# A change to a kernel

A Trainium2 kernel in raw Bass. Each change is traced through the code before it is run; then its result is given, and at the end why.

## The inputs

From the reference program:

~~~python
D_MODEL = 1024
BATCH = 1
SEQ = 256
DEPTH = 2
CHUNK = 64
HEAD_DIM = 64
ROT_DIM = HEAD_DIM // 4
ROPE_THETA = 500000.0
N_HEADS_A = 6
N_HEADS_B = 5
N_HEADS_C = 5
WIDTH_A = N_HEADS_A * HEAD_DIM
WIDTH_B = N_HEADS_B * HEAD_DIM
WIDTH_C = N_HEADS_C * HEAD_DIM
MIX_WIDTH = WIDTH_A + WIDTH_B + WIDTH_C
IDX_HEADS = 8
IDX_DIM = 64
TOPK_MAX = 256
PREV_CHUNKS = 8
BAND = (PREV_CHUNKS + 1) * CHUNK
REL_CLIP = 128
Q_BLOCK = 128
N_BRANCH = 3
FFN_HIDDEN = -(-8 * D_MODEL // (3 * 256)) * 256
RMS_EPS = 1e-6
FORGET_BIAS_LO = 2.0
FORGET_BIAS_HI = 6.0
SPLIT_SIZES = (WIDTH_A, WIDTH_A, WIDTH_A, IDX_HEADS * IDX_DIM, IDX_DIM, IDX_HEADS,
               3 * WIDTH_B, 3 * WIDTH_C, N_HEADS_C, N_BRANCH * D_MODEL)
IN_WIDTH = sum(SPLIT_SIZES)
N_MIXERS = 2
MOBA_HEADS = 16
MOBA_BLOCK = 256
MOBA_TOPK = 3
MOBA_Q_CHUNK = 32
DIL_GROUPS = ((128, 1), (512, 4), (2048, 16))
DIL_HEADS_PER_GROUP = 4
DIL_HEADS = DIL_HEADS_PER_GROUP * len(DIL_GROUPS)
DIL_BLOCK = 128
def setup_inputs(seed=0):
    out = dict(first_inputs(seed))
    for name, value in second_inputs(seed + 1).items():
        if name != "x":
            out[name + "_2"] = value
    return out
def setup_inputs(seed=0):
    import zlib
    import numpy as np
    out = dict(_drawn_inputs(seed))
    spreads = {}
    factors = {'ada_b': 3.32, 'norm1_g': 3.155}
    for name, (base, spread) in spreads.items():
        noise = np.random.default_rng([zlib.crc32(name.encode()), seed]).standard_normal(out[name].shape)
        drawn = base * np.exp(spread * noise) if base else spread * noise
        out[name] = __import__('jax').numpy.asarray(drawn.astype(out[name].dtype))
    for name, factor in factors.items():
        out[name] = (out[name] * factor).astype(out[name].dtype)
    return out
~~~

## The kernel

This version passes the check below. Parts that the changes do not touch are left out, as marked.

~~~python
from contextlib import ExitStack
import numpy as np
import concourse.bass as bass
from concourse import mybir
F32 = mybir.dt.float32
F32R = mybir.dt.float32r
I32 = mybir.dt.int32
ALU = mybir.AluOpType
ACT = mybir.ActivationFunctionType
AX_X = mybir.AxisListType.X
P = 128
S = 256
NT = S // P
D = 1024
KT = D // P
CW = 512
DEPTH = 2
DH = 64
# ... lines 19 to 21 left out
DFF = 4096
# ... lines 23 to 26 left out
ALPHA = (2.0 * DEPTH) ** 0.25
# ... lines 28 to 86 left out
    at, cols = {}, 0
    for name, a in parts:
        at[name] = (cols, cols + a.shape[1])
# ... lines 90 to 93 left out
        self.sem, self.name, self.known, self.new = sem, name, book[0], book[1]
        self.count = 0
    def mark(self, event):
        self.count += 1
        self.new[self.name, event] = self.count
        return 1
    def at(self, event):
        return self.known[self.name, event] if self.known else 1
# ... lines 102 to 104 left out
    pair = [0]
    def chunk(key, src, row0, ktiles, col0, ncols, steps=None):
# ... lines 107 to 111 left out
            u["tiles"] = [[(k0 + i, i)] for i in range(n)] if steps is None else steps[k0 // UNIT_K]
# ... lines 113 to 116 left out
    def vec(name, src, col0, ncols=CW):
# ... lines 118 to 125 left out
        return dict(key=("ada", l, c), kind="ada", units=units)
# ... lines 127 to 186 left out
        late = [ada(l, 8), ada(l, 9)] if l == 0 else []
# ... lines 188 to 191 left out
        for cc in range(D // CW):
# ... lines 193 to 197 left out
        for cc in range(D // CW):
# ... lines 199 to 217 left out
        for cc in range(1 if l + 1 < DEPTH else 0, D // CW):
# ... lines 219 to 221 left out
        heads = (MOBA_H, DIL_H)[i]
# ... lines 223 to 226 left out
        for cc in range(2):
# ... lines 228 to 231 left out
        for cc in range(2):
# ... lines 233 to 236 left out
    for kind in ("ada", "w"):
        for n, u in enumerate(u for u in stream if u["kind"] == kind):
            u["index"] = n
    last = {}
# ... lines 241 to 243 left out
        last[place] = c["key"]
# ... lines 245 to 253 left out
    kind = "MD"[i]
# ... lines 255 to 258 left out
def program(nc, ctx, dram, out, cat, book):
    chunks, stream = plan()
    by_key = {c["key"]: c for c in chunks}
# ... lines 262 to 285 left out
    X, _ = place("x_rows", [P, NT, D])
    O, _ = place("o_rows", [P, NT, D])
    HT, _ = place("turned", [P, KT + 1, 2, S], F32R)
    RAW, _ = place("raw_units", [P, NR, UNIT_K, CW])
    HI_, _ = place("hi_units", [P, NH, UNIT_K, CW], F32R)
    LO, _ = place("lo_units", [P, NH, UNIT_K, CW], F32R)
    VEC, _ = place("row_vectors", [P, NV, CW])
    PROJ, union = place("proj_rows", [P, NT, PROJ_W])
    GATES, gates_at = place("gate_rows", [P, NT, 3 * D])
    ADA_G, _ = place("ada_units", [P, NG, UNIT_K, CW], at=gates_at)
    AT, _ = place("turned_wide", [P, DFF // P, 2, S], F32R, at=union)
    TG, _ = place("ffn_tanh", [P, 2, NT, CW], at=union + FFN // P * 2 * S * 4)
    RT, _ = place("mlp_relu", [P, 2, NT, CW], at=union + DFF // P * 2 * S * 4)
    one_end = union + max(FFN // P * 2 * S * 4 + 2 * NT * CW * 4, NT * (PROJ_W + 3 * D) * 4)
    MOD, mod_at = place("mod_rows", [P, 6 * D], at=-(-one_end // 64) * 64)
    free_at = [mod_at]
    def in_mod(name, shape):
        t, at = place(name, shape, at=free_at[0])
# ... lines 304 to 306 left out
    QKT = in_mod("qk_turned", [P, 2, 2 * S])
# ... lines 308 to 311 left out
    QKV, _ = place("qkv_rows", [P, NT, 3 * D], at=union)
    RTMP, _ = place("rotary_tmp", [P, 2, CW], at=union + DFF // P * 2 * S * 4)
# ... lines 314 to 317 left out
    SM, _ = place("scores", [P, 3, 3 * P])
    PT, pt_at = place("probs_turned", [P, 2, 3 * P])
    MB, _ = place("bias_masks", [P, HB, S])
    CM, cm_at = place("forget_masks", [P, HC, 3 * P])
    ADA_M, _ = place("ada_units_2", [P, NC, UNIT_K, CW], at=pt_at)
    assert pt_at + NC * UNIT_K * CW * 4 <= cm_at + HC * 3 * P * 4
    n_const = cat["eps"][1]
    CON, _ = place("constants", [P, n_const])
    DILM, _ = place("dilated_masks", [P, 3, S], at=cm_at)
    SMALL, _ = place("small", [P, 420])
    SQ = SM[:, :, :].rearrange("p a b -> p (a b)")[:, 0:NT * CW].rearrange("p (t n) -> p t n", t=NT)
    POS, _ = place("positions_int", [P, NT], I32)
    RB, _ = place("rel_rows", [DEPTH * HB, 2 * REL + 1], at=cm_at)
    RE, _ = place("rel_extended", [DEPTH * HB, 3 * P], at=cm_at + 2048)
    assert max(top) <= nc.sbuf_usable_end, (max(top), nc.sbuf_usable_end)
    scratch = nc.dram_tensor("rel_scratch", [DEPTH * HB, 3 * P], F32)
    def con(name):
        a, b = cat[name]
        return CON[:, a:b]
# ... lines 337 to 345 left out
    MX, NM, RS, RR = (small(48) for _ in range(4))
    STAT = small(24)
    MV, RSTD, NMR = small(4), small(2), small(2)
# ... lines 349 to 355 stand in the diff
    N_SM = 3
    GATE_STEP = 2
    def sem(name):
# ... lines 359 to 371 left out
    vec_used = signal("vec_used")
    product = signal("product")
    drained = signal("drained")
# ... lines 375 to 377 left out
    rows = signal("rows")
    act_side = signal("act_side")
# ... lines 380 to 383 left out
    exped = signal("exped")
    p_in_psum = signal("p_in_psum")
    p_turned = signal("p_turned")
    p_turned_act = signal("p_turned_act")
    headed = signal("headed")
    head_out = signal("head_out")
    forget = signal("forget")
    chain = signal("chain")
# ... lines 392 to 407 left out
        if what in ("norm1_g", "norm2_g"):
            return drained, ("ada", ix[0], ix[1] + (2 if what == "norm1_g" else 8))
        if what in ("ada_b", "b_in", "b_gate"):
# ... lines 411 to 414 left out
    def _(sp):
# ... lines 416 to 418 left out
        for item in stream:
            if item["kind"] == "vec":
                n = item["index"]
                if n >= NV:
                    signal_, event = freed_by(vectors[n - NV])
# ... lines 424 to 434 left out
            if item["kind"] == "ada":
# ... lines 436 to 438 left out
                    sp.wait_ge(drained.sem, drained.at(("ffo", 0, 1)))
# ... lines 440 to 443 left out
                src = dram["ada_w"][l].rearrange("(p k) n -> p k n", p=P)[:, i * UNIT_K:(i + 1) * UNIT_K, c * CW:(c + 1) * CW]
                sp.dma_start(ada_raw(item), src).then_inc(ada_in[item["home"]][item["slot"]], 16)
            else:
                src, row0, n, col0, ncols = item["src"]
# ... lines 448 to 458 left out
                sp.wait_ge(vec_used.sem, vec_used.at(("ln_mlp_b", 1, 1)))
# ... lines 460 to 462 left out
    def _(pool):
        for u in (i for i in ring if i["kind"] == "w"):
            s, n, w = u["index"] % NH, u["n"], u["ncols"]
            pool.wait_ge(hi_ready.sem, hi_ready.at(u["index"]))
            for b in range(n):
                pool.tensor_tensor(LO[:, s, b, 0:w], RAW[:, u["slot"], b, 0:w], HI_[:, s, b, 0:w].bitcast(F32),
                                   ALU.subtract).then_inc(lo_ready.sem, lo_ready.mark((u["index"], b)))
    @block.tensor
# ... lines 471 to 481 stand in the diff
            s, w = u["index"] % NH, u["ncols"]
# ... lines 483 to 488 stand in the diff
                    passes = ((0, HI_), (0, LO), (1, HI_))
                    for q, (part, W) in enumerate(passes):
                        ins = pe.matmul(BANK[2 * c["pair"] + t][:, 0:w], xs[:, part, :], W[:, s, b, 0:w],
                                        start=(i == 0 and m == 0 and q == 0),
                                        stop=(i == len(c["units"]) - 1 and m == len(nt) - 1 and q == 2))
            if tiles[-1] == NT - 1:
# ... lines 495 to 508 stand in the diff
                pe.wait_ge(turned_lo.sem, turned_lo.at((tag, "tile", n - 2)))
            signal_, event = ready(t, half)
            pe.wait_ge(signal_.sem, signal_.at(event))
            for j in range(4):
                ins = pe.transpose(BANK[(TQ, TP)[n % 2]][:, j * P:(j + 1) * P],
                                   src[:, t, (4 * half + j) * P:(4 * half + j + 1) * P], con("ident"))
            ins.then_inc(turned.sem, turned.mark((tag, "tile", n)))
# ... lines 516 to 523 stand in the diff
                if i >= 2:
                    turn_tile(tag, src, i, ready)
            for i in range(SPLIT):
                pe.wait_ge(turned_lo.sem, turned_lo.at((tag, "tile", 2 + i // 2)))
                unit(c, i, A, (1,))
# ... lines 529 to 534 left out
                      start=True, stop=True).then_inc(product.sem, product.mark(c["key"]))
        def gemms(A, n=None, until=None):
# ... lines 537 to 543 left out
        def turn(tag, src, groups, n, ready, ntiles=KT):
# ... lines 545 to 547 left out
            signal_, event = ready(g)
# ... lines 549 to 557 left out
        def turn_and_start(tag, src, ready, A, ntiles=KT, turned_before=0, between=None):
            n_groups = -(-ntiles // 2)
            c = todo.pop(0)
            for n in range(n_groups + 1):
                if between and n == 2:
                    ada_sum(between)
                if turned_before <= n < n_groups:
                    turn(tag, src, range(n_groups), n, ready, ntiles)
# ... lines 566 to 572 stand in the diff
            for i in range(len(c["units"])):
                if i == 2 * last - 2:
                    turn_ffn(pe, turned, turned_lo, rows, drained, tag, last, width, BANK, TQ, TP, O, con)
# ... lines 576 to 584 stand in the diff
                    pe.wait_ge(qk_turned.sem, qk_turned.at((tag, h // 2)))
                    last = h + 1 - 2 * len(pipe["sb"])
                    if last >= 0:
                        by = exped if heads[last]["kind"] == "I" else masked
                        pe.wait_ge(by.sem, by.at((tag, last)))
                    if h == 0 and heads[0]["kind"] == "I":
                        pe.wait_ge(drained.sem, drained.at(("ada", tag, (7, 9)[tag])))
# ... lines 592 to 596 left out
                    for n in range(2):
                        rows_ = slice(n * DH, (n + 1) * DH)
                        pe.matmul(score_bank(pipe, h + n)[:, S:S + P], pipe["qk"][rows_, slot, 0:P], kk[rows_, 0:P], start=True, stop=True)\
                            .then_inc(scored.sem, scored.mark((tag, h + n)))
                if k < len(heads) and k % 2 == 0:
# ... lines 602 to 605 left out
                    with_k = one["kind"] != "I" or one["h"] == 0
                    for what, at in (("q", 0), ("k", S))[:2 if with_k else 1]:
                        for t in range(NT):
# ... lines 609 to 644 stand in the diff
            def weave(k, l=l):
                if 3 <= k < 3 + HC + 1:
                    forget_products(l, k - 3)
                if k >= GATE_STEP and todo[0]["key"][0:2] == ("gate", l):
                    c = todo[0]
                    unit(c, (k - GATE_STEP) % 4, HT)
                    if (k - GATE_STEP) % 4 == 3:
                        todo.pop(0)
# ... lines 653 to 659 left out
                        .then_inc(forget.sem, forget.mark((l, "cols")))
# ... lines 661 to 673 left out
            ready = lambda g: (head_out, (l, kinds[g]))
# ... lines 675 to 685 left out
            ready = lambda g: (drained, ("branch", l, g // 2, "A"))
            turn(("y", l), O, range(4), 0, ready)
            turn(("y", l), O, range(4), 1, ready)
            branch(1, "B")
# ... lines 690 to 697 stand in the diff
                    for what in ("ffg", "ffu"):
                        if (what, j) != ("ffg", 0):
                            c = todo.pop(0)
                            assert c["key"] == (what, l, j)
                            for i in range(len(c["units"])):
                                unit(c, i, HT)
# ... lines 704 to 732 stand in the diff
        c = by_key[key]
        if c["kind"] == "ada":
            e.wait_ge(product.sem, product.at(key))
# ... lines 736 to 741 stand in the diff
        else:
            e.wait_ge(unit_used.sem, unit_used.at(last_unit[key]))
        return BANK[2 * by_key[key]["pair"] + t]
    @block.scalar
    def _(act):
# ... lines 747 to 758 left out
        def prep_chunk(key, ahead=NH):
            prep(last_unit[key] + 1 + ahead)
        def turn_hi(tag, A, ntiles=KT, order=None, part=slice(None)):
            for m, g in list(enumerate(order or range(-(-ntiles // 2))))[part]:
                n = min(2, ntiles - 2 * g)
                act.wait_ge(turned.sem, turned.at((tag, g)))
                act.activation(A[:, 2 * g:2 * g + n, 0, :], BANK[(TQ, TP)[m % 2]][:, 0:n * S].rearrange("p (k s) -> p k s", k=n),
                               ACT.Copy).then_inc(turned_hi.sem, turned_hi.mark((tag, g)))
        def turn_hi_ffn(tag, j, n):
            for t in range(NT):
                act.wait_ge(turned.sem, turned.at((tag, j, t)))
                act.activation(AT[:, 4 * j:4 * j + n, 0, t * P:(t + 1) * P], BANK[(TQ, TP)[t]][:, 0:n * P].rearrange("p (k s) -> p k s", k=n),
                               ACT.Copy).then_inc(turned_hi.sem, turned_hi.mark((tag, j, t)))
        def turn_hi_tile(tag, A, n):
            t, half = n // 2, n % 2
            act.wait_ge(turned.sem, turned.at((tag, "tile", n)))
# ... lines 775 to 787 stand in the diff
            act.activation(NMR[:, 0:1], con("eps")[:, 0:1], ACT.Sqrt).then_inc(act_chain.sem, act_chain.mark(("table", tag)))
        def root(tag, dst, src, eps, scale):
            act.wait_ge(rows.sem, rows.at(("var", tag)))
            act.activation(dst, src, ACT.Sqrt, scale=scale, bias=con("eps")[:, eps:eps + 1])\
                .then_inc(act_side.sem, act_side.mark(("root", tag)))
        def across_norm(key, tag, rms, next_tag):
            m = min(SPLIT, len(by_key[key]["units"]))
            upto = last_unit[key] + 1 + NH - m
            prep(upto)
# ... lines 797 to 803 stand in the diff
                for half in range(2):
                    prep(upto + min(m, 2 * t + half + 1))
                    if next_tag is not None:
                        turn_hi_tile(next_tag, HT, 2 * t + half)
        def attention(tag, heads, weave, pipe):
            for k in range(len(heads) + (pipe["turn"] if pipe["act_copies"] else pipe["score"])):
                weave(k)
                if k < len(heads) and k % 2 == 0:
                    hd, p = heads[k], k // 2
                    bank = BANK[TQ]
# ... lines 814 to 816 left out
                        act.wait_ge(scored.sem, scored.at((tag, 2 * (p - pipe["n_qk"]) + 1)))
# ... lines 818 to 844 left out
                        act.wait_ge(headed.sem, headed.at((tag, h - pipe["n_pt"])))
# ... lines 846 to 856 left out
        for what, dst in (("sin", SIN), ("cos", COS)):
# ... lines 858 to 862 left out
        for half in range(2):
# ... lines 864 to 867 left out
        for l in range(DEPTH):
# ... lines 869 to 880 left out
            first = by_key[("gate", l, 0)]["units"][0]["index"]
# ... lines 882 to 885 left out
            def weave(k, l=l):
                if k == 1:
                    act.wait_ge(rows.sem, rows.at(("nabs", l)))
                    act.activation(ZE, ZA, ACT.Exp).then_inc(act_side.sem, act_side.mark(("ze", l)))
                if k == 2:
                    act.wait_ge(rows.sem, rows.at(("zu", l)))
                    act.activation(ZL, ZU, ACT.Ln).then_inc(act_side.sem, act_side.mark(("zl", l)))
                prep(first + min(max(k - GATE_STEP, 0) + 1, 4 * N_GATE) + 3)
                if k >= 6 + GATE_STEP and (k - 6 - GATE_STEP) % 4 == 0:
                    gate_tanh((k - 6 - GATE_STEP) // 4)
# ... lines 896 to 909 left out
            n_ff = -(-FFN // CW)
            for j in range(n_ff):
                n = min(CW, FFN - j * CW)
                prep_chunk(("ffg", l, j))
                banks = product_ready(act, ("ffg", l, j))
                for t in range(NT):
                    if j >= 2:
                        act.wait_ge(drained.sem, drained.at(("ffu", l, j - 2)))
                    ins = act.activation(TG[:, j % 2, t, 0:n], banks[t][:, 0:n], ACT.Tanh, scale=0.5)
                ins.then_inc(act_side.sem, act_side.mark(("tg", l, j)))
                if j:
                    turn_hi_ffn(("a", l), j - 1, CW // P)
                prep_chunk(("ffu", l, j))
            first = by_key[("ffo", l, 0)]["units"][0]["index"]
            prep(first + 2 * n_ff - 4 + NH)
# ... lines 925 to 931 stand in the diff
            for j in range(-(-3 * len(heads) * DH // CW)):
                prep_chunk(("qkv", i, j))
            attention(("two", i), heads, lambda k: None, TWO)
            if i == 1:
                act.wait_ge(rows.sem, rows.at("group_max"))
                act.activation(MX[:, 0:3 * 4 * NT], NM[:, 0:3 * 4 * NT], ACT.Exp, scale=-1.0)\
                    .then_inc(act_side.sem, act_side.mark("group_exp"))
# ... lines 939 to 941 left out
            for j in range(DFF // CW):
                prep_chunk(("mi", i, j))
                banks = product_ready(act, ("mi", i, j))
                if j >= 2:
                    act.wait_ge(rows.sem, rows.at(("a2", i, j - 2)))
# ... lines 947 to 951 left out
            first = by_key[("mo", i, 0)]["units"][0]["index"]
# ... lines 953 to 957 left out
    def _(dve):
        v = nc.vector
        step = [0]
        def link(ins):
            step[0] += 1
            ins.then_inc(chain.sem, chain.mark(step[0]))
            dve.wait_ge(chain.sem, step[0])
        def tell(ins, signal_, event):
            ins.then_inc(signal_.sem, signal_.mark(event))
            dve.wait_ge(signal_.sem, signal_.at(event))
        def say(ins, event):
            tell(ins, rows, event)
# ... lines 970 to 978 left out
        def may_begin(l, c):
            earlier = [key for key in ada_order[:ada_order.index(("ada", l, c))] if key[2] % 2 == c % 2]
# ... lines 981 to 1002 left out
        def ada_drain(key):
            _, l, c = key
            cols = slice(c * CW, (c + 1) * CW)
            b = vec_ready(dve, ("ada_b", l, c))
            bank = product_ready(dve, key)[0]
# ... lines 1008 to 1016 left out
        def before(key):
# ... lines 1018 to 1027 left out
        def turn_lo(tag, A, ntiles=KT, order=None, part=slice(None)):
# ... lines 1029 to 1040 left out
        def turn_lo_tile(tag, A, n):
            t, half = n // 2, n % 2
            dve.wait_ge(turned_hi.sem, turned_hi.at((tag, "tile", n)))
# ... lines 1044 to 1053 stand in the diff
                dve.wait_ge(act_side.sem, act_side.at(("squares", tag, half)))
            say(v.tensor_tensor(STAT[:, 0:NT], STAT[:, 0:NT], STAT[:, 2:2 + NT], ALU.add), ("var", tag))
            dve.wait_ge(act_side.sem, act_side.at(("root", tag)))
            link(v.reciprocal(RR[:, 0:NT], RSTD))
        def h_rows(tag, shift, halves=range(2)):
            for half in halves:
                for t in range(NT):
                    cols = slice(half * CW, (half + 1) * CW)
# ... lines 1062 to 1064 left out
        def across_norm(take, norm, next_tag):
            take(0, 0)
            take(0, 1)
            norm(0)
# ... lines 1069 to 1077 stand in the diff
                turn_lo_tile(next_tag, HT, 3)
        def reciprocal_root(tag, t):
            dve.wait_ge(act_side.sem, act_side.at(("root", (tag, t))))
            link(v.reciprocal(RR[:, t:t + 1], RSTD[:, t:t + 1]))
        def across_rms(key, gain, factor, tag, coef, shift, next_tag):
            def take(t, step):
                if step == 0:
# ... lines 1085 to 1110 stand in the diff
                        say(ins, ("h", tag, t, half))
            across_norm(take, norm, next_tag)
# ... lines 1113 to 1118 stand in the diff
                if 0 <= h < len(heads):
                    hd = heads[h]
                    if hd["kind"] == "I":
                        dve.wait_ge(exped.sem, exped.at((tag, h)))
# ... lines 1123 to 1130 left out
                    else:
                        dve.wait_ge(scored.sem, scored.at((tag, h)))
                        if h >= N_SM and heads[h - N_SM]["kind"] != "I":
                            dve.wait_ge(p_in_psum.sem, p_in_psum.at((tag, h - N_SM)))
                        m1, m0 = mask_of(hd)
                        m = 2 * h
                        bank = score_bank(pipe, h)
# ... lines 1138 to 1155 stand in the diff
                if h % 2 == 0:
                    dve.wait_ge(exped.sem, exped.at((tag, h + 1)))
                    link(v.reciprocal(RR[:, m:m + 4], RS[:, m:m + 4]))
                dve.wait_ge(headed.sem, headed.at((tag, h)))
# ... lines 1160 to 1202 left out
        for l in range(DEPTH):
# ... lines 1204 to 1279 left out
            def weave(k, l=l):
                if k in (1, 2):
                    log_forget(k - 1)
                if k == 3:
                    dve.wait_ge(forget.sem, forget.at((l, "cols")))
                    link(v.tensor_copy(F8, BANK[TP][:, 0:2 * HC]))
                    logf_wide(0)
                elif 4 <= k < 4 + HC:
                    c = k - 4
                    dve.wait_ge(forget.sem, forget.at((l, c)))
                    v.scalar_tensor_tensor(CM[:, c, 0:S], BANK[TP][:, 0:S], F8[:, HC + c:HC + c + 1], con("causal"), ALU.subtract, ALU.add)
                    link(v.scalar_tensor_tensor(CM[:, c, S:S + P], BANK[TP][:, 0:P], F8[:, c:c + 1], con("causal")[:, P:S], ALU.subtract, ALU.add))
                    if c + 1 < HC:
                        logf_wide(c + 1)
                if HI - HB <= k < HI:
                    h = k - (HI - HB)
                    dve.wait_ge(bias_in[h], 16 * (l + 1))
                    link(v.scalar_tensor_tensor(MB[:, h, :], MB[:, h, :], 1 / SCALE, con("band")[:, ::-1], ALU.mult, ALU.add))
# ... lines 1298 to 1317 left out
            def branch_out(cc, b):
# ... lines 1319 to 1322 left out
                banks = product_ready(dve, key)
# ... lines 1324 to 1347 left out
            def add_to_x(key, gain, factor, coef):
                cc = key[-1]
                before(key)
                banks = product_ready(dve, key)
                for t in range(NT):
                    ins = v.scalar_tensor_tensor(banks[t][:, :], banks[t][:, :], factor, MOD[:, gain + cc * CW:gain + (cc + 1) * CW], ALU.mult, ALU.mult)
# ... lines 1354 to 1364 stand in the diff
            for j in range(n_ff):
                n = min(CW, FFN - j * CW)
                kg, ku = ("ffg", l, j), ("ffu", l, j)
                before(kg)
                banks = product_ready(dve, kg)
                dve.wait_ge(act_side.sem, act_side.at(("tg", l, j)))
# ... lines 1371 to 1377 left out
                banks = product_ready(dve, ku)
# ... lines 1379 to 1384 left out
            following = ("n1", l + 1) if more else "final"
            add_to_x(("ffo", l, 0), 5 * D, 1.0, D if more else None)
            across_rms(("ffo", l, 1), 5 * D, 1.0, following, D if more else None, 0,
                       following if more else ("x", 0))
        stats = STAT.rearrange("p (t c s) -> p t c s", t=NT, c=2)
# ... lines 1390 to 1427 stand in the diff
                        say(ins, ("h", tag, 0, half))
            across_norm(take, norm, next_tag)
        for i in range(2):
# ... lines 1431 to 1433 left out
            for j in range(-(-w // CW)):
                key = ("qkv", i, j)
                n = min(CW, w - j * CW)
                banks = product_ready(dve, key)
                rot = max(0, min(n, 2 * nh * DH - j * CW))
                for t in range(NT):
                    if rot:
                        r = rot // DH
                        four = lambda a: a.rearrange("p (h two d) -> p h two d", two=2, d=DH // 2)
                        wide = lambda name: con(name).rearrange("p (two d) -> p two d", two=2).unsqueeze(1).to_broadcast([P, r, 2, DH // 2])
# ... lines 1444 to 1458 left out
            else:
# ... lines 1460 to 1467 left out
                n2 = 4 * NT
# ... lines 1469 to 1494 left out
                    dve.wait_ge(turned.sem, turned.at((("a2", i), j - 2, 1)))
# ... lines 1496 to 1504 left out
    signal_, event = (drained, ("ffu", tag[1], j)) if tag[0] == "a" else (rows, (*tag, j))
# ... lines 1506 to 1520 left out
def traced(nc, arrays, cat, book):
    dram = {}
    for name, a in arrays.items():
        short = name.removeprefix("in_").removesuffix("_2")
        dram[short] = nc.dram_tensor(name, a.shape, mybir.dt.from_np(a.dtype), kind="ExternalInput").ap()
# ... lines 1526 to 1538 left out
~~~

## The check

Each version is built for the chip and then run in the instruction-level simulator with its race detector on. The run must end, and the outputs must be finite and agree with the reference within bounds. A version can fail by a data race, a semaphore race, a deadlock, NaN or inf, wrong values, a read of memory that it has not written, or a refusal by the build. The simulator fills memory that was never written with NaN and refuses most reads of bytes that still belong to an earlier tile.

## Change 1, to the kernel above

~~~diff
--- before.py
+++ after.py
@@ -349,7 +349,7 @@
     BANK = [ctx.enter_context(nc.psum_tensor(f"bank{i}", [P, CW], F32)) for i in range(8)]
     SB_ = (4, 5)
     TQ, TP = 6, 7
-    ONE = dict(score=1, turn=3, weigh=4, qk=QKT, pt=PT, n_pt=2, n_qk=2, sb=(SB_,), tp=(TP,), act_copies=False)
+    ONE = dict(score=1, turn=3, weigh=3, qk=QKT, pt=PT, n_pt=2, n_qk=2, sb=(SB_,), tp=(TP,), act_copies=False)
     TWO = dict(score=3, turn=5, weigh=7, qk=QKT2, pt=PT2, n_pt=3, n_qk=3, sb=(SB_, (0, 2)), tp=(TP, 3, 1), act_copies=True)
     def score_bank(pipe, h):
         return BANK[pipe["sb"][h // 2 % len(pipe["sb"])][h % 2]]
@@ -471,11 +471,15 @@
     def _(pe):
         todo = [c for c in chunks]
         def pair_free(c):
+            what, i, *half = c["before"]
+            if half == [1] and what in ("wo", "mo") or c["before"] == ("ffo", 1, 1):
+                pe.wait_ge(vec_used.sem, vec_used.at(("final_g", 1) if what == "ffo" else ({"wo": "ln_mix_b", "mo": "ln_mlp_b"}[what], i, 1)))
+                return
             if c["before"][0] == "mi":
                 pe.wait_ge(act_side.sem, act_side.at(("relu", *c["before"][1:])))
             else:
                 pe.wait_ge(drained.sem, drained.at(c["before"]))
-        def unit(c, i, A, tiles=range(NT)):
+        def unit(c, i, A, tiles=range(NT), between=None):
             u = c["units"][i]
             if i == 0 and tiles[0] == 0 and c["before"] is not None:
                 pair_free(c)
@@ -483,6 +487,8 @@
             nt = [(a, b) for tile in u["tiles"] for a, b in tile]
             for t in tiles:
                 for m, (a, b) in enumerate(nt):
+                    if m and between:
+                        between()
                     if t == tiles[0]:
                         pe.wait_ge(lo_ready.sem, lo_ready.at((u["index"], b)))
                     xs = A[:, a, :, t * P:(t + 1) * P]
@@ -495,14 +501,17 @@
                 ins.then_inc(unit_used.sem, unit_used.mark(u["index"]))
             elif i == len(c["units"]) - 1:
                 ins.then_inc(product.sem, product.mark(("first tile", c["key"])))
-        def ending(A):
+        def ending(A, following=None):
             c = todo.pop(0)
             n = len(c["units"])
             for i in range(n - SPLIT):
                 unit(c, i, A)
             for t in range(NT):
                 for i in range(max(0, n - SPLIT), n):
-                    unit(c, i, A, (t,))
+                    last = following is not None and (t, i) == (NT - 1, n - 1)
+                    unit(c, i, A, (t,), (lambda: turn_tile(*following[:2], 0, following[2])) if last else None)
+            if following is not None:
+                turn_tile(*following[:2], 1, following[2])
         def turn_tile(tag, src, n, ready):
             t, half = n // 2, n % 2
             if n >= 2:
@@ -516,8 +525,6 @@
         def beginning(tag, src, ready, A):
             c = todo.pop(0)
             assert len(c["units"]) == SPLIT
-            turn_tile(tag, src, 0, ready)
-            turn_tile(tag, src, 1, ready)
             for i in range(SPLIT):
                 pe.wait_ge(turned_lo.sem, turned_lo.at((tag, "tile", i // 2)))
                 unit(c, i, A, (0,))
@@ -566,7 +573,7 @@
                 if n:
                     pe.wait_ge(turned_lo.sem, turned_lo.at((tag, n - 1)))
                     unit(c, n - 1, A)
-        def wide(tag, n, name):
+        def wide(tag, n, name, following):
             c = todo.pop(0)
             last = n - 1
             width = (FFN - last * CW if name == "ffo" else CW) // P
@@ -576,9 +583,30 @@
                 pe.wait_ge(turned_lo.sem, turned_lo.at((tag, i // 2, 1)))
                 unit(c, i, AT)
             sums()
-            ending(AT)
+            ending(AT, following)
         def attention(tag, heads, src, weave, pipe):
             real = lambda h: 0 <= h < len(heads) and heads[h]["kind"] != "I"
+            n_tp = len(pipe["tp"])
+            def weigh_head(h):
+                if real(h):
+                    bank = BANK[pipe["tp"][h % n_tp]]
+                    copied = p_turned_act if pipe["act_copies"] and h % 2 else p_turned
+                    pe.wait_ge(copied.sem, copied.at((tag, h)))
+                    v = heads[h]["v"]
+                    pt = pipe["pt"][:, h % pipe["n_pt"], :]
+                    pe.matmul(bank[:, 384:448], pt[:, 0:P], src[:, 0, v:v + DH], start=True, stop=True)
+                    pe.matmul(bank[:, 448:512], pt[:, P:2 * P], src[:, 0, v:v + DH], start=True, stop=False)
+                    pe.matmul(bank[:, 448:512], pt[:, 2 * P:3 * P], src[:, 1, v:v + DH], start=False, stop=True)\
+                        .then_inc(headed.sem, headed.mark((tag, h)))
+            def turn_head(h):
+                if real(h):
+                    pe.wait_ge(exped.sem, exped.at((tag, h)))
+                    if real(h - n_tp):
+                        pe.wait_ge(head_out.sem, head_out.at((tag, h - n_tp)))
+                    bank = BANK[pipe["tp"][h % n_tp]]
+                    for at, cols in ((0, slice(S, S + P)), (P, slice(0, P)), (2 * P, slice(P, S))):
+                        ins = pe.transpose(bank[:, at:at + P], SM[:, h % N_SM, cols], con("ident"))
+                    ins.then_inc(p_in_psum.sem, p_in_psum.mark((tag, h)))
             for k in range(len(heads) + pipe["weigh"]):
                 h = k - pipe["score"]
                 if 0 <= h < len(heads) and h % 2 == 0:
@@ -609,36 +637,30 @@
                             cols = KEY2[:, t, :] if one[what] == two[what] else src[:, t, one[what]:one[what] + 2 * DH]
                             ins = pe.transpose(BANK[TQ][:, at + t * P:at + (t + 1) * P], cols, con("ident"))
                     ins.then_inc(qk_in_psum.sem, qk_in_psum.mark((tag, k // 2)))
-                n_tp = len(pipe["tp"])
-                h = k - pipe["weigh"]
-                if real(h):
-                    bank = BANK[pipe["tp"][h % n_tp]]
-                    copied = p_turned_act if pipe["act_copies"] and h % 2 else p_turned
-                    pe.wait_ge(copied.sem, copied.at((tag, h)))
-                    v = heads[h]["v"]
-                    pt = pipe["pt"][:, h % pipe["n_pt"], :]
-                    pe.matmul(bank[:, 384:448], pt[:, 0:P], src[:, 0, v:v + DH], start=True, stop=True)
-                    pe.matmul(bank[:, 448:512], pt[:, P:2 * P], src[:, 0, v:v + DH], start=True, stop=False)
-                    pe.matmul(bank[:, 448:512], pt[:, 2 * P:3 * P], src[:, 1, v:v + DH], start=False, stop=True)\
-                        .then_inc(headed.sem, headed.mark((tag, h)))
-                weave(k)
-                h = k - pipe["turn"]
-                if real(h):
-                    pe.wait_ge(exped.sem, exped.at((tag, h)))
-                    if real(h - n_tp):
-                        pe.wait_ge(head_out.sem, head_out.at((tag, h - n_tp)))
-                    bank = BANK[pipe["tp"][h % n_tp]]
-                    for at, cols in ((0, slice(S, S + P)), (P, slice(0, P)), (2 * P, slice(P, S))):
-                        ins = pe.transpose(bank[:, at:at + P], SM[:, h % N_SM, cols], con("ident"))
-                    ins.then_inc(p_in_psum.sem, p_in_psum.mark((tag, h)))
+                if pipe["turn"] == pipe["weigh"]:
+                    turn_head(k - pipe["turn"])
+                    weave(k)
+                    weigh_head(k - pipe["weigh"])
+                else:
+                    weigh_head(k - pipe["weigh"])
+                    weave(k)
+                    turn_head(k - pipe["turn"])
+        def x_rows(i):
+            def ready(t, half):
+                if t == 0:
+                    return rows, ("h", "final" if i == 0 else ("end2", 0), 0, half)
+                return vec_used, ("final_g", half) if i == 0 else ("ln_mlp_b", 0, half)
+            return ready
         pe.wait_ge(const_in, 16)
         for c in range(3):
             ada_sum(todo.pop(0))
         for l in range(DEPTH):
+            n1_rows = lambda t, half: (rows, ("h", ("n1", 1), t, half))
+            n2_rows = lambda t, half, l=l: (rows, ("h", ("n2", l), t, half))
             if l == 0:
                 turn_and_start(("n1", l), O, lambda g: (rows, ("h", ("n1", l), g // 2)), HT, between=todo.pop(0))
             else:
-                beginning(("n1", l), O, lambda t, half: (rows, ("h", ("n1", l), t, half)), HT)
+                beginning(("n1", l), O, n1_rows, HT)
             gemms(HT, until=("proj",))
             heads = heads_one()
             pe.wait_ge(drained.sem, drained.at(("proj", l, N_PROJ - 1)))
@@ -690,8 +712,8 @@
             branch(1, "A")
             turn_and_start(("y", l), O, ready, AT, turned_before=2)
             sums()
-            ending(AT)
-            beginning(("n2", l), O, lambda t, half: (rows, ("h", ("n2", l), t, half)), HT)
+            ending(AT, (("n2", l), O, n2_rows))
+            beginning(("n2", l), O, n2_rows, HT)
             n_ff = -(-FFN // CW)
             for j in range(n_ff):
                 if j < n_ff:
@@ -704,29 +726,25 @@
                         sums()
                         if what == "ffg" and j:
                             turn_ffn(pe, turned, turned_lo, rows, drained, ("a", l), j - 1, min(CW, FFN - (j - 1) * CW) // P, BANK, TQ, TP, O, con)
-            wide(("a", l), n_ff, "ffo")
+            wide(("a", l), n_ff, "ffo", (("n1", 1), O, n1_rows) if l + 1 < DEPTH else (("x", 0), X, x_rows(0)))
         for i in range(2):
             heads = heads_two(i)
-            def start(t, half, i=i):
-                if t == 0:
-                    return rows, ("h", "final" if i == 0 else ("end2", 0), 0, half)
-                return vec_used, ("final_g", half) if i == 0 else ("ln_mlp_b", 0, half)
-            beginning(("x", i), X, start, HT)
+            beginning(("x", i), X, x_rows(i), HT)
             gemms(HT, until=("qkv",))
             pe.wait_ge(drained.sem, drained.at(("qkv", i, -(-3 * len(heads) * DH // CW) - 1)))
             attention(("two", i), heads, QKV, lambda k: None, TWO)
             turn_and_start(("o2", i), O, lambda g: (rows, "weighted") if i else (head_out, (("two", 0), len(heads) - 1 if g else 3)),
                            HT, len(heads) * DH // P)
-            ending(HT)
-            beginning(("m", i), X, lambda t, half, i=i: (vec_used, ("ln_mix_b", i, half)) if t else
-                      (rows, ("h", ("mid", i), 0, half)), HT)
+            m_rows = lambda t, half, i=i: (vec_used, ("ln_mix_b", i, half)) if t else (rows, ("h", ("mid", i), 0, half))
+            ending(HT, (("m", i), X, m_rows))
+            beginning(("m", i), X, m_rows, HT)
             for j in range(DFF // CW):
                 if j:
                     c = todo.pop(0)
                     for u in range(len(c["units"])):
                         unit(c, u, HT)
                     turn_ffn(pe, turned, turned_lo, rows, drained, ("a2", i), j - 1, CW // P, BANK, TQ, TP, O, con)
-            wide(("a2", i), DFF // CW, "mo")
+            wide(("a2", i), DFF // CW, "mo", (("x", 1), X, x_rows(1)) if i == 0 else None)
         assert not todo
     last_unit = {c["key"]: c["units"][-1]["index"] for c in chunks if c["kind"] == "gemm"}
     def product_ready(e, key):
@@ -736,6 +754,8 @@
             return [BANK[SB_[key[2] % 2]]]
         e.wait_ge(unit_used.sem, unit_used.at(last_unit[key]))
         return [BANK[2 * c["pair"] + t] for t in range(NT)]
+    def pair_banks(key):
+        return [BANK[2 * by_key[key]["pair"] + t] for t in range(NT)]
     def tile_ready(e, key, t):
         if t == 0:
             e.wait_ge(product.sem, product.at(("first tile", key)))
@@ -775,13 +795,13 @@
             act.activation(A[:, 4 * half:4 * half + 4, 0, t * P:(t + 1) * P],
                            BANK[(TQ, TP)[n % 2]][:, :].rearrange("p (k s) -> p k s", k=4), ACT.Copy)\
                 .then_inc(turned_hi.sem, turned_hi.mark((tag, "tile", n)))
-        def squares(tag, half, event, tiles=range(NT)):
+        def squares(tag, half, event, tiles=range(NT), banks=None):
             signal_, name = event
             act.wait_ge(signal_.sem, signal_.at(name))
             if half:
                 act.wait_ge(act_side.sem, act_side.at(("squares", tag, 0)))
             for t in tiles:
-                ins = act.activation(SQ[:, t, :], X[:, t, half * CW:(half + 1) * CW], ACT.Square,
+                ins = act.activation(SQ[:, t, :], banks[t][:, :] if banks else X[:, t, half * CW:(half + 1) * CW], ACT.Square,
                                      accum_out=STAT[:, 2 * half + t:2 * half + t + 1])
             ins.then_inc(act_side.sem, act_side.mark(("squares", tag, half) if len(tiles) == NT else ("squares", tag, half, *tiles)))
         def bring_root_table(tag):
@@ -797,7 +817,7 @@
             bring_root_table(tag)
             for t in range(NT):
                 if rms:
-                    squares(tag, 1, (drained, key if t else (*key, "first tile")), (t,))
+                    squares(tag, 1, (rows, ("x", key, t)), (t,), pair_banks(key) if tag == "final" else None)
                     root((tag, t), RSTD[:, t:t + 1], STAT[:, t:t + 1], 0, 1.0 / D)
                 else:
                     root((tag, t), RSTD[:, t:t + 1], MV[:, 2 * t + 1:2 * t + 2], 1, 1.0)
@@ -925,7 +945,7 @@
             turn_hi_ffn(("a", l), n_ff - 1, (FFN - (n_ff - 1) * CW) // P)
             following = ("n1", l + 1) if l + 1 < DEPTH else "final"
             prep_chunk(("ffo", l, 0))
-            squares(following, 0, (drained, ("ffo", l, 0)))
+            squares(following, 0, (drained, ("ffo", l, 0)), banks=pair_banks(("ffo", l, 0)) if l + 1 == DEPTH else None)
             across_norm(("ffo", l, 1), following, True, following if l + 1 < DEPTH else ("x", 0))
         for i in range(2):
             heads = heads_two(i)
@@ -1044,10 +1064,10 @@
             part = A[:, 4 * half:4 * half + 4, :, t * P:(t + 1) * P]
             tell(v.tensor_tensor(part[:, :, 1, :], BANK[(TQ, TP)[n % 2]][:, :].rearrange("p (k s) -> p k s", k=4),
                                  part[:, :, 0, :].bitcast(F32), ALU.subtract), turned_lo, (tag, "tile", n))
-        def scaled(half, coef, tiles=range(NT)):
+        def scaled(half, coef, tiles=range(NT), to=None):
             for t in tiles:
                 cols = slice(half * CW, (half + 1) * CW)
-                ins = v.tensor_tensor(O[:, t, cols], X[:, t, cols], MOD[:, coef + half * CW:coef + (half + 1) * CW], ALU.mult)
+                ins = v.tensor_tensor(to[t][:, :] if to else O[:, t, cols], X[:, t, cols], MOD[:, coef + half * CW:coef + (half + 1) * CW], ALU.mult)
             link(ins)
         def root_of_squares(tag):
             for half in range(2):
@@ -1069,9 +1089,9 @@
             if next_tag is not None:
                 turn_lo_tile(next_tag, HT, 0)
             take(1, 0)
+            take(1, 1)
             if next_tag is not None:
                 turn_lo_tile(next_tag, HT, 1)
-            take(1, 1)
             norm(1)
             if next_tag is not None:
                 turn_lo_tile(next_tag, HT, 2)
@@ -1085,26 +1105,30 @@
                     bank = tile_ready(dve, key, t)
                     link(v.scalar_tensor_tensor(bank[:, :], bank[:, :], factor, MOD[:, gain + CW:gain + 2 * CW], ALU.mult, ALU.mult))
                     return
-                xs = X[:, t, CW:2 * CW]
-                bank = BANK[2 * by_key[key]["pair"] + t]
-                tell(v.tensor_tensor(xs, xs, bank[:, :], ALU.add), drained, key if t else (*key, "first tile"))
+                bank, xs = pair_banks(key)[t][:, :], X[:, t, CW:2 * CW]
+                say(v.tensor_tensor(bank if coef is None else xs, xs, bank, ALU.add), ("x", key, t))
             def norm(t):
+                first, second = pair_banks((*key[:2], 0))[t], pair_banks(key)[t]
                 if coef is not None:
-                    scaled(1, coef, (t,))
+                    ins = v.tensor_tensor(second[:, :], X[:, t, CW:2 * CW], MOD[:, coef + CW:coef + 2 * CW], ALU.mult)
+                    if t:
+                        tell(ins, drained, key)
+                    else:
+                        link(ins)
                 if t == 0:
                     dve.wait_ge(act_side.sem, act_side.at(("squares", tag, 0)))
                 dve.wait_ge(act_side.sem, act_side.at(("squares", tag, 1, t)))
                 say(v.tensor_tensor(STAT[:, t:t + 1], STAT[:, t:t + 1], STAT[:, 2 + t:3 + t], ALU.add), ("var", (tag, t)))
                 reciprocal_root(tag, t)
-                for half in range(2):
+                for half, bank in ((0, first), (1, second)):
                     cols = slice(half * CW, (half + 1) * CW)
                     if coef is not None:
-                        say(v.scalar_tensor_tensor(O[:, t, cols], O[:, t, cols], RR[:, t:t + 1],
+                        say(v.scalar_tensor_tensor(O[:, t, cols], bank[:, :], RR[:, t:t + 1],
                                                    MOD[:, shift + half * CW:shift + (half + 1) * CW], ALU.mult, ALU.add),
                             ("h", tag, t, half))
                         continue
                     g = vec_ready(dve, ("final_g", half))
-                    ins = v.scalar_tensor_tensor(X[:, t, cols], X[:, t, cols], RR[:, t:t + 1], g, ALU.mult, ALU.mult)
+                    ins = v.scalar_tensor_tensor(X[:, t, cols], bank[:, :], RR[:, t:t + 1], g, ALU.mult, ALU.mult)
                     if t:
                         vec_free(("final_g", half), ins)
                     else:
@@ -1113,6 +1137,17 @@
         def vec_free(name, ins):
             tell(ins, vec_used, name)
         def attention(tag, heads, mask_of, weave, pipe, outputs, late=None):
+            n_tp = len(pipe["tp"])
+            real = lambda h: 0 <= h < len(heads) and heads[h]["kind"] != "I"
+            def put_out(h):
+                if real(h):
+                    outputs(h, heads[h], BANK[pipe["tp"][h % n_tp]])
+            def copy_turned(h):
+                if real(h) and not (pipe["act_copies"] and h % 2):
+                    dve.wait_ge(p_in_psum.sem, p_in_psum.at((tag, h)))
+                    if real(h - pipe["n_pt"]):
+                        dve.wait_ge(headed.sem, headed.at((tag, h - pipe["n_pt"])))
+                    tell(v.tensor_copy(pipe["pt"][:, h % pipe["n_pt"], :], BANK[pipe["tp"][h % n_tp]][:, 0:3 * P]), p_turned, (tag, h))
             for k in range(len(heads) + pipe["weigh"]):
                 weave(k)
                 h = k - pipe["score"]
@@ -1138,18 +1173,13 @@
                         v.tensor_tensor_reduce(SM[:, h % N_SM, S:S + P], bank[:, S:S + P], m0, -SCALE, -PICKED, ALU.add, ALU.min, NM[:, m:m + 1])
                         tell(v.tensor_tensor_reduce(SM[:, h % N_SM, 0:S], bank[:, 0:S], m1, -SCALE, -PICKED, ALU.add, ALU.min, NM[:, m + 1:m + 2]),
                              masked, (tag, h))
-                n_tp = len(pipe["tp"])
-                h = k - pipe["weigh"]
-                if 0 <= h < len(heads) and heads[h]["kind"] != "I":
-                    outputs(h, heads[h], BANK[pipe["tp"][h % n_tp]])
-                if late:
+                if pipe["turn"] == pipe["weigh"]:
+                    copy_turned(k - pipe["turn"])
                     late(k)
-                h = k - pipe["turn"]
-                if 0 <= h < len(heads) and heads[h]["kind"] != "I" and not (pipe["act_copies"] and h % 2):
-                    dve.wait_ge(p_in_psum.sem, p_in_psum.at((tag, h)))
-                    if h >= pipe["n_pt"] and heads[h - pipe["n_pt"]]["kind"] != "I":
-                        dve.wait_ge(headed.sem, headed.at((tag, h - pipe["n_pt"])))
-                    tell(v.tensor_copy(pipe["pt"][:, h % pipe["n_pt"], :], BANK[pipe["tp"][h % n_tp]][:, 0:3 * P]), p_turned, (tag, h))
+                    put_out(k - pipe["weigh"])
+                else:
+                    put_out(k - pipe["weigh"])
+                    copy_turned(k - pipe["turn"])
         def scaled_output(tag):
             def put(h, hd, bank):
                 m = 2 * h
@@ -1354,11 +1384,11 @@
                 link(ins)
                 for t in range(NT):
                     xs = X[:, t, cc * CW:(cc + 1) * CW]
-                    ins = v.tensor_tensor(xs, xs, banks[t][:, :], ALU.add)
+                    ins = v.tensor_tensor(banks[t][:, :] if coef is None else xs, xs, banks[t][:, :], ALU.add)
                 tell(ins, drained, key)
                 after(key)
                 if coef is not None:
-                    scaled(cc, coef)
+                    scaled(cc, coef, to=banks)
             add_to_x(("wout", l, 0), 2 * D, 0.5, 4 * D)
             across_rms(("wout", l, 1), 2 * D, 0.5, ("n2", l), 4 * D, 3 * D, ("n2", l))
             n_ff = -(-FFN // CW)
@@ -1390,38 +1420,33 @@
         def residual(key):
             banks = product_ready(dve, key)
             for t in range(NT):
-                xs = X[:, t, 0:CW]
-                ins = v.scalar_tensor_tensor(xs, xs, ALPHA, banks[t][:, :], ALU.mult, ALU.add)
+                ins = v.scalar_tensor_tensor(banks[t][:, :], X[:, t, 0:CW], ALPHA, banks[t][:, :], ALU.mult, ALU.add)
+            link(ins)
+            for t in range(NT):
+                ins = v.bn_stats(stats[:, t, 0, :], banks[t][:, :])
             tell(ins, drained, key)
-            for t in range(NT):
-                ins = v.bn_stats(stats[:, t, 0, :], X[:, t, 0:CW])
-            link(ins)
         def across_ln(key, tag, names, next_tag):
             g_name, b_name, i = names
             def take(t, step):
-                xs = X[:, t, CW:2 * CW]
                 if step == 0:
                     bank = tile_ready(dve, key, t)
-                    ins = v.scalar_tensor_tensor(xs, xs, ALPHA, bank[:, :], ALU.mult, ALU.add)
-                    if t:
-                        tell(ins, drained, key)
-                    else:
-                        link(ins)
+                    link(v.scalar_tensor_tensor(bank[:, :], X[:, t, CW:2 * CW], ALPHA, bank[:, :], ALU.mult, ALU.add))
                 else:
-                    link(v.bn_stats(stats[:, t, 1, :], xs))
+                    link(v.bn_stats(stats[:, t, 1, :], pair_banks(key)[t][:, :]))
             def norm(t):
                 say(v.bn_aggr(MV[:, 2 * t:2 * t + 2], STAT[:, 12 * t:12 * t + 12]), ("var", (tag, t)))
                 reciprocal_root(tag, t)
                 for half in range(2):
                     xs = X[:, t, half * CW:(half + 1) * CW]
+                    bank = pair_banks(key if half else (*key[:2], 0))[t][:, :]
                     g = vec_ready(dve, (g_name, i, half))
-                    ins = v.scalar_tensor_tensor(xs, xs, MV[:, 2 * t:2 * t + 1], g, ALU.subtract, ALU.mult)
+                    ins = v.scalar_tensor_tensor(bank, bank, MV[:, 2 * t:2 * t + 1], g, ALU.subtract, ALU.mult)
                     if t:
                         vec_free((g_name, i, half), ins)
                     else:
                         link(ins)
                     b = vec_ready(dve, (b_name, i, half))
-                    ins = v.scalar_tensor_tensor(xs, xs, RR[:, t:t + 1], b, ALU.mult, ALU.add)
+                    ins = v.scalar_tensor_tensor(xs, bank, RR[:, t:t + 1], b, ALU.mult, ALU.add)
                     if t:
                         vec_free((b_name, i, half), ins)
                     else:
~~~

### Trace

1. Hunks in order.
- `ONE`: weigh 4 to 3, equal to turn; bank TP=7.
- `pair_free`: new wait on `vec_used` for before-keys (wo,i,1), (mo,i,1), (ffo,1,1).
- `unit`/`ending`/`beginning`/`wide`: turn tiles 0 and 1 (banks TQ=6, TP=7) move into `ending`.
- PE `attention`: order turn, weave, weigh for ONE.
- `pair_banks`; `squares` may read PSUM pairs and waits on `rows ("x",key,t)`.
- `scaled(to=banks)`; `across_norm` moves `take(1,1)` ahead of `turn_lo_tile(…,1)`.
- `across_rms`, `add_to_x`, `residual`, `across_ln`: sums stay in the PSUM pair banks, not X or O.
- DVE `attention`: order copy, late, put for ONE.

2. `pair_free` unpacking. `what, i, *half = c["before"]`: printed keys have three or four items, such as ("branch",l,cc,"A"), so the unpack succeeds. Precedence gives `(half==[1] and what in (...)) or ==("ffo",1,1)`. The events ("final_g",1), ("ln_mix_b",i,1), ("ln_mlp_b",i,1) are marked by `vec_free` at t=1. Each is the last DVE read of that pair's tile-1 bank, and tile 0 is read earlier behind linked instructions. These are exactly the keys whose `drained` mark was removed, so every `at` lookup resolves.

3. Does a first-column pair get overwritten while the norm still needs it? `add_to_x` tells `drained (wout,l,0)` and then runs `scaled(cc, coef, to=banks)`, which writes the pair again. `norm` reads it as `first`. A PE writer gated only by `drained (wout,l,0)` could collide.
- The chunk after (wout,l,1) is started by `beginning`. Its tile 0 waits `turned_lo (tag,"tile",i//2)`, told after `norm(0)`, and it writes bank 2·pair+0 only.
- Tile 1 waits `turned_lo (tag,"tile",2+i//2)`, told after `norm(1)`, whose last loop reads `first` and `second` for t=1.
- All later PE work follows in program order.
The same holds for `residual` (wo/mo,i,0) and (ffo,l,0). After ("mo",1,1) no chunk follows. Those two `turned_lo` waits close it. `before(key)` and `after(key)` are left out.

4. The ACT read of PSUM in `squares("final",0,…, banks=pair_banks(("ffo",1,0)))`. It waits `drained (ffo,1,0)`, told by the add that writes `banks[t]` when `coef is None`. `coef` is None there, so `scaled` does not touch the pair. DVE next reads it in `norm(0)` after `act_side ("squares",tag,0)`, which covers both tiles. For half 1, ACT waits `rows ("x",key,t)`, and DVE reads `second` after `("squares",tag,1,t)`. When `coef` is set, ACT reads X and DVE reads X, both reads. Each bank has one engine at a time.

5. Operand legality. The Trainium skill, PSUM — Partial Sum Buffer, allows a VectorE instruction at most one tensor input from PSUM.
- `tensor_tensor(bank, xs, bank)`: one.
- `scalar_tensor_tensor(banks[t], X, ALPHA, banks[t])`: one.
- `(bank, bank, MV, g)` and `(xs, bank, RR, b)`: one.
- `(O, bank, RR, MOD)`: one.
All PSUM writes are fp32. `bn_stats` moves to a PSUM source of 512 columns; the Trainium skill does not say anything particular about that instruction, and VectorE may read PSUM.

6. Values. For "final", X[:, t, both halves] is not updated by the adds; the bank holds x+y and `X = bank·RR·g`, the same result. For layer norm, bank = αx+y, then (bank−mean)·g, then X = bank·rstd+b, the same arithmetic. X half 1 is read in `take(t,0)` before `norm(t)` writes it. `residual` links before `bn_stats`, and `tell` waits on itself.

7. Moved turn tiles: deadlock? In `ending`, the last unit at t=1 calls `between` when `m` is nonzero. `turn_tile(…,0)` waits ("h",tag,0,0), which needs `norm(0)`. That needs "first tile", incremented at unit (t=0, n−1), already issued. ACT's `prep(upto)` comes before `squares`, so `hi_ready` for the last unit does not depend on the turn.
- DVE order: norm(0), turn_lo 0, take(1,0), take(1,1), turn_lo 1.
- PE order: turn 0, rest of the unit, `unit_used`, turn 1 (waits h(0,1), told in norm(0)).
- ACT order: squares t0, root, turn_hi 0, turn_hi 1, squares t1. turn_hi 1 needs only PE, and ("x",key,1) needs only `unit_used`.
No cycle forms. The transposes go to bank 6 or 7, outside the open accumulation bank.

8. How often does `between` run? It runs once per m≥1. `UNIT_K` is left out, but printed code fixes it: `turn_and_start` runs one unit per group of 2 k-tiles, and `beginning` maps four half-tiles of 4 k-tiles to `i // 2`, which means SPLIT=4 units of 2. So `nt` has m=0,1 and there is one call. FFN = 2816 = 22 k-tiles = 11 full units, DFF gives 16, and D gives 4. The wo chunk for i=1 has 12 heads·64/128 = 6 tiles, 3 units, and `max(0, n−SPLIT)` handles it. Whether wout uses the `steps` variant is left out.

9. Are TQ and TP free at the earlier point? In `wide`, the last `turn_ffn` is followed by waits `turned_lo (tag,i//2,1)` before `ending`. In `turn_and_start`, the final trip waits `turned_lo (tag,n−1)`. Both banks have been read out by then. The writes into HT by turn_hi 0 now occur while `ending(HT, (("m",i),X,m_rows))` still reads HT.
- turn_hi 0 writes `A[:, 0:4, 0, 0:P]`, tile 0.
- The remaining matmuls read tile 1, columns P:2P.
- Tile-0 matmuls finished before "first tile", which precedes h(0,0) and then `turned`.
The column ranges are disjoint and the overlap is ordered. The O source for n2/n1 is written by DVE after those `turned_lo` waits.

10. ONE attention, bank TP, h=k−3.
- PE `turn_head(h)` waits `head_out (h−1)`, told at DVE step k−1.
- DVE copies, then PE weighs after `p_turned (h)`, then DVE `put_out` runs after `headed`.
- The mask for h=k−1 waits `p_in_psum (k−4)`, issued at PE step k−1.
- `exped (h+1)` for even h is head k−2, masked at step k−1.
These all point backward. The ACT loop length does not use `weigh`.

11. Weave against TP. `forget_products(l,k−3)` for k=3..8 writes TP, and DVE reads it in `weave(k)`. In the new order it sits between `turn_head` and `weigh_head`. In the old order it followed `weigh(k−4)` with no `head_out` wait, so the passing code needs non-real heads there. The test `heads[0]["kind"]=="I"` and IDX_HEADS=8 put heads 0..7 as kind I, so h=k−3=0..5 is not real and TP is untouched at k≤8. The first real head is h=8 at k=11. `heads_one` itself is left out.

12. Shorter loop. With 8+16=24 heads, k ends at 26, not 27. The gate has 3072/512 = 6 chunks, 24 units, at k=2..25, so it fits on PE. `late(k)` is left out, along with whatever follows the loop. It is non-None for ONE, and TWO takes the other branch, so the unguarded call is safe. ACT's `gate_tanh` schedule is unchanged.

13. Weighing. No printed line yields a certain fault. The riskiest new access is the reuse of the first-column pair after `drained` is told early, closed by `pe.wait_ge(turned_lo.sem, turned_lo.at((tag,"tile",2+i//2)))`. Next come the ONE reorder against the unseen `late` and forget code, as a race or a hang, and a repeated `between`. The forecast is a pass.

Verdict before the run: it passes the check (chance of passing: 66 in 100).

### Result

The version passed the check. It also gave the right result on a Trainium2 chip.

## Why change 1 passed

A near version failed with a data race:

~~~text
PsumBankConflict: PSUM bank conflict (core 0): Activation READ(bank2) and the earlier DVE READ(bank2) both use PSUM bank 2, partitions 0-31, and nothing orders them: the earlier instruction is DVE instruction #417 and engine Activation is only synchronized with DVE instructions through #416.
Prior Instruction I-14589 : DVE TensorTensor wait:S[rows]>=16 out=[dt.float32@bank4_set:[[512, 128], [1, 512]]] in=[dt.float32@bank2_set:[[512, 128], [1, 512]], dt.float32@mod_rows_62_set+4608:[[6144, 128], [1, 512]]] op=AluOpType.mult  update:S[chain]++1
[cut]
~~~

From that version to this one (the hunks that bear on the fault; one other is left out):

~~~diff
--- before.py
+++ after.py
@@ -820,10 +818,6 @@
             for t in range(NT):
                 if rms:
-                    banks = pair_banks(key)
-                    squares(tag, 1, (rows, ("x", key, t)), (t,), banks)
+                    squares(tag, 1, (rows, ("x", key, t)), (t,), pair_banks(key) if tag == "final" else None)
                     root((tag, t), RSTD[:, t:t + 1], STAT[:, t:t + 1], 0, 1.0 / D)
-                    if tag != "final":
-                        act.activation(X[:, t, CW:2 * CW], banks[t][:, :], ACT.Copy)\
-                            .then_inc(act_side.sem, act_side.mark(("x rows", key, t)))
                 else:
                     root((tag, t), RSTD[:, t:t + 1], MV[:, 2 * t + 1:2 * t + 2], 1, 1.0)
@@ -1112,14 +1106,10 @@
                     link(v.scalar_tensor_tensor(bank[:, :], bank[:, :], factor, MOD[:, gain + CW:gain + 2 * CW], ALU.mult, ALU.mult))
                     return
-                earlier = {("ffo", 0): ("wout", 0, 1), ("wout", 1): ("ffo", 0, 1), ("ffo", 1): ("wout", 1, 1)}.get(key[:2])
-                if earlier:
-                    dve.wait_ge(act_side.sem, act_side.at(("x rows", earlier, t)))
-                bank = pair_banks(key)[t]
-                say(v.tensor_tensor(bank[:, :], X[:, t, CW:2 * CW], bank[:, :], ALU.add), ("x", key, t))
+                bank, xs = pair_banks(key)[t][:, :], X[:, t, CW:2 * CW]
+                say(v.tensor_tensor(bank if coef is None else xs, xs, bank, ALU.add), ("x", key, t))
             def norm(t):
                 first, second = pair_banks((*key[:2], 0))[t], pair_banks(key)[t]
                 if coef is not None:
-                    ins = v.tensor_tensor(BANK[SB_[t]][:, :], second[:, :], MOD[:, coef + CW:coef + 2 * CW], ALU.mult)
-                    second = BANK[SB_[t]]
+                    ins = v.tensor_tensor(second[:, :], X[:, t, CW:2 * CW], MOD[:, coef + CW:coef + 2 * CW], ALU.mult)
                     if t:
                         tell(ins, drained, key)
~~~

The easiest place to break was the second-column pair in `across_rms`, used by both ScalarE and VectorE. The rule is in the Trainium skill, PSUM — Partial Sum Buffer: two engines on one bank and quadrant at once collide, read against read included. The message agrees.

In the near version's `across_norm`, `squares` always read `banks`, and its only wait on VectorE was `rows ("x", key, t)`. Directly after that `say`, `norm` issued `v.tensor_tensor(BANK[SB_[t]][:, :], second[:, :], MOD[...], ALU.mult)`, ahead of its `act_side` waits. That is I-14589: in bank2, out bank4 (`SB_[0]`), offset 4608 = 4·D + CW, the `wout` call at t=0. ScalarE had waited for #416, the add, but not #417. The reader is likely `squares`: the `ACT.Copy` follows `root`, which waits for the later ("var", …) event.

Here two lines keep the engines apart. `pair_banks(key) if tag == "final" else None` sends `squares` to PSUM only for "final", and `bank if coef is None else xs` puts the sum where `squares` reads it. With `coef` set, ScalarE reads X while the multiply writes `second`. For "final", `coef` is None, the multiply is skipped, and VectorE's next read of the bank follows `act_side.at(("squares", tag, 1, t))`.

The trace in hindsight. The forecast was right. Step 4 decided it, at the place where the near version failed; step 13 ranked step 3's pair reuse higher.

False: step 1, "sums stay in the PSUM pair banks, not X or O": with `coef` set, `across_rms` and `add_to_x` still add into X. Step 2, "exactly the keys": the `(*key, "first tile")` marks on `drained` went too.

No step noted that `drained` for `key` is told before `norm(1)` reads `second`; step 3's `turned_lo` waits cover it.

Steps 3, 7, 8, 11 and 12 rested on left-out lines (`before`/`after`, `prep`, `UNIT_K`, `heads_one`, `late`). The run settles step 13's doubts: no race, hang or wrong value from `late`, the forget code or `between`.

To carry over. When a change leaves an intermediate in a PSUM bank so that ScalarE reads it there, list every VectorE access to that bank between the event ScalarE waits on and the wait for ScalarE's completion. A read counts as much as a write.
